# Two-layer trunk: windowed pooling, spatial gate, stick-breaking attention, squared-ReLU MLP

A Trainium2 kernel in Tile, and a series of changes to it. Each change is traced through the code, then its result is given.

The kernel keeps the residual stream as [128 features, 512 tokens] tiles in reversed token order and runs two layers of attention, pooling and gate mixers, output projection and MLP. Each float32 operand of a projection is split into a high and a low float32r part, and `mm3` sums three matmuls per operand pair on the tensor engine into one PSUM bank. The weights in `order` stream from DRAM through `raw`, `wh` and `wl` with two slots each; `prefetch` and `next_w` drain `order` as a first-in, first-out list. Attention walks 32 units: `sticks` makes weights with sigmoids and a product scan, `attend` transposes the previous unit's weights and multiplies them with the values, and `fill` slips projection steps in between. Semaphores and slot waits are generated from tile accesses, so the number of `bufs` per tag and the code order decide what can wait for what.

## The reference

~~~python
import jax, jax.numpy as jnp
from jax import lax
import numpy as np
D_MODEL = 1024
BATCH = 1
SEQ = 1024
DEPTH = 2
MIX_WIDTH = D_MODEL
POOL_WIDTH = D_MODEL // 4
SG_WIDTH = D_MODEL // 4
SB_WIDTH = D_MODEL // 2
POOL_WINDOWS = (2, 4, 8, 16)
N_POOL_GROUPS = len(POOL_WINDOWS)
POOL_GW = POOL_WIDTH // N_POOL_GROUPS
CHUNK = 128
SG_HEADS = 4
SG_HD = SG_WIDTH // SG_HEADS
SB_HD = 64
SB_HEADS = SB_WIDTH // SB_HD
Q_BLOCK = 128
IN_COLS = POOL_WIDTH + 2 * SG_WIDTH + 3 * SB_WIDTH
D_FF = 4 * D_MODEL
EPS = 1e-6
kernel_name = "hybrid_pool_sgmlp_stickbreak_block"
def rms_norm(x, g):
    xf = x.astype(jnp.float32)
    y = xf * lax.rsqrt(jnp.mean(xf * xf, axis=-1, keepdims=True) + EPS)
    return (y * g.astype(jnp.float32)).astype(x.dtype)
def pool_mixer(h, w_grp, scale):
    B, S, _ = h.shape
    hf = h.astype(jnp.float32)
    cs = jnp.cumsum(hf, axis=1)
    t = jnp.arange(S)
    pooled = []
    for gi, w in enumerate(POOL_WINDOWS):
        c = cs[..., gi * POOL_GW:(gi + 1) * POOL_GW]
        lag = jnp.pad(c, ((0, 0), (w, 0), (0, 0)))[:, :S]
        cnt = jnp.minimum(t + 1, w).astype(jnp.float32)[None, :, None]
        pooled.append((c - lag) / cnt)
    d = (jnp.concatenate(pooled, axis=-1) - hf).astype(h.dtype)
    d = d.reshape(B, S, N_POOL_GROUPS, POOL_GW)
    y = jnp.einsum('bsgc,gcd->bsgd', d, w_grp).reshape(B, S, POOL_WIDTH)
    return y * scale
def spatial_gate(z, g_norm, w_s, b_s):
    B, S, _ = z.shape
    u, v = z[..., :SG_WIDTH], z[..., SG_WIDTH:]
    v = rms_norm(v, g_norm)
    v = v.reshape(B, S // CHUNK, CHUNK, SG_HEADS, SG_HD)
    mask = jnp.tril(jnp.ones((CHUNK, CHUNK), dtype=w_s.dtype))
    sv = jnp.einsum('hts,bnshc->bnthc', w_s * mask, v)
    sv = sv + b_s.T[None, None, :, :, None]
    return u * sv.reshape(B, S, SG_WIDTH)
def stick_breaking_attention(q, k, v):
    B, S, _ = q.shape
    nb = S // Q_BLOCK
    q = q.reshape(B, S, SB_HEADS, SB_HD).transpose(0, 2, 1, 3)
    k = k.reshape(B, S, SB_HEADS, SB_HD).transpose(0, 2, 1, 3)
    v = v.reshape(B, S, SB_HEADS, SB_HD).transpose(0, 2, 1, 3)
    qb = q.reshape(B, SB_HEADS, nb, Q_BLOCK, SB_HD).transpose(2, 0, 1, 3, 4)
    inv_sqrt_d = 1.0 / np.sqrt(SB_HD).astype(np.float32)
    tk = jnp.arange(S)
    def block(args):
        i, qi = args
        z = jnp.einsum('bhqd,bhkd->bhqk', qi, k).astype(jnp.float32) * inv_sqrt_d
        tq = i * Q_BLOCK + jnp.arange(Q_BLOCK)
        causal = (tk[None, :] < tq[:, None])[None, None]
        log_beta = jax.nn.log_sigmoid(z)
        log_1m = jnp.where(causal, jax.nn.log_sigmoid(-z), 0.0)
        after = lax.cumsum(log_1m, axis=3, reverse=True) - log_1m
        a = jnp.where(causal, jnp.exp(log_beta + after), 0.0)
        return jnp.einsum('bhqk,bhkd->bhqd', a.astype(v.dtype), v)
    out = lax.map(block, (jnp.arange(nb), qb))
    return out.transpose(1, 0, 3, 2, 4).reshape(B, S, SB_WIDTH)
def setup_inputs(seed: int = 0) -> dict:
    key = jax.random.key(seed)
    ks = jax.random.split(key, 16)
    f32 = jnp.float32
    nrm = lambda k, shape, s: jax.random.normal(k, shape, f32) * s
    return {
        "x": jax.random.normal(ks[0], (BATCH, SEQ, D_MODEL), f32),
        "norm1": 1.0 + nrm(ks[1], (DEPTH, D_MODEL), 0.02),
        "w_in": nrm(ks[2], (DEPTH, D_MODEL, IN_COLS), D_MODEL ** -0.5),
        "pool_w": nrm(ks[3], (DEPTH, N_POOL_GROUPS, POOL_GW, POOL_GW), POOL_GW ** -0.5),
        "pool_scale": 1.0 + nrm(ks[4], (DEPTH, POOL_WIDTH), 0.02),
        "sg_norm": 1.0 + nrm(ks[5], (DEPTH, SG_WIDTH), 0.02),
        "sg_w": nrm(ks[6], (DEPTH, SG_HEADS, CHUNK, CHUNK), 0.5 * CHUNK ** -0.5),
        "sg_b": 1.0 + nrm(ks[7], (DEPTH, SG_HEADS, CHUNK), 0.1),
        "w_out": nrm(ks[8], (DEPTH, MIX_WIDTH, D_MODEL), MIX_WIDTH ** -0.5),
        "norm2": 1.0 + nrm(ks[9], (DEPTH, D_MODEL), 0.02),
        "w_up": nrm(ks[10], (DEPTH, D_MODEL, D_FF), D_MODEL ** -0.5),
        "w_down": nrm(ks[11], (DEPTH, D_FF, D_MODEL), 0.5 * D_FF ** -0.5),
        "final_norm": 1.0 + nrm(ks[12], (D_MODEL,), 0.02),
    }
def reference(x, norm1, w_in, pool_w, pool_scale, sg_norm, sg_w, sg_b, w_out, norm2, w_up, w_down, final_norm):
    c1 = POOL_WIDTH
    c2 = c1 + 2 * SG_WIDTH
    c3 = c2 + SB_WIDTH
    c4 = c3 + SB_WIDTH
    for l in range(DEPTH):
        h = rms_norm(x, norm1[l])
        proj = h @ w_in[l]
        a_in, b_in = proj[..., :c1], proj[..., c1:c2]
        q, k, v = proj[..., c2:c3], proj[..., c3:c4], proj[..., c4:]
        ya = pool_mixer(a_in, pool_w[l], pool_scale[l])
        yb = spatial_gate(jax.nn.gelu(b_in), sg_norm[l], sg_w[l], sg_b[l])
        yc = stick_breaking_attention(q, k, v)
        x = x + jnp.concatenate([ya, yb, yc], axis=-1) @ w_out[l]
        h = rms_norm(x, norm2[l])
        x = x + jnp.square(jax.nn.relu(h @ w_up[l])) @ w_down[l]
    return rms_norm(x, final_norm)
_drawn_inputs = setup_inputs
def setup_inputs(seed=0):
    import zlib
    import numpy as np
    out = dict(_drawn_inputs(seed))
    spreads = {}
    factors = {'norm1': 3.154, 'pool_scale': 6.15, 'sg_norm': 8.0, 'norm2': 4.087, 'final_norm': 2.892}
    for name, (base, spread) in spreads.items():
        noise = np.random.default_rng([zlib.crc32(name.encode()), seed]).standard_normal(out[name].shape)
        drawn = base * np.exp(spread * noise) if base else spread * noise
        out[name] = __import__('jax').numpy.asarray(drawn.astype(out[name].dtype))
    for name, factor in factors.items():
        out[name] = (out[name] * factor).astype(out[name].dtype)
    return out
~~~

## The kernel

This version passes the check below.

~~~python
import concourse.bass as bass
import concourse.tile as tile
from concourse import mybir
from concourse.masks import make_identity
F32 = mybir.dt.float32
F32R = mybir.dt.float32r
AF = mybir.ActivationFunctionType
ALU = mybir.AluOpType
PSUM = bass.MemoryType.PSUM
P = 128
S = 1024
D = 1024
KT = D // P
CH = 512
NB = S // P
DEPTH = 2
NFT = 32
GRP = 4
NS = 4
NA = 8
NBIG = 4
BLK = (15, 11, 7, 3)
def SCHED(fill, spread, vs, p0, v_steps, qk_steps):
    fill[0] = p0 + vs[0:4]
    fill[2] = vs[4:6]
    fill[3] = vs[6:8]
    spread(qk_steps(1), 4, 8)
    spread(v_steps(1) + qk_steps(2), 8, 16)
    spread(qk_steps(3), 16, 24)
MULS = "pv"
EPS = 1e-6
WINDOWS = ((2, 4), (8, 16))
PADW = 16
GELU_A = 0.044715
GELU_B = 1.5957691216057308
ISQ = 0.125
C_N1 = 0
C_N2 = C_N1 + DEPTH * KT
C_NF = C_N2 + DEPTH * KT
C_PS = C_NF + KT
C_IC = C_PS + DEPTH * 2
C_END = C_IC + 2 * PADW
def trunk_kernel(tc, xT, w_in, w_out, w_up, w_down, pool_w, sgw, sgb, sgn, cst, outT):
    nc = tc.nc
    per = tc.alloc_tile_pool(name="per", bufs=1) if False else None
    from contextlib import ExitStack
    with ExitStack() as ctx:
        per = ctx.enter_context(tc.tile_pool(name="per", bufs=1))
        pps = ctx.enter_context(tc.tile_pool(name="pps", bufs=1, space=PSUM))
        ident = per.tile([P, P], F32, name="ident")
        make_identity(nc, ident)
        ones = per.tile([P, 2], F32, name="ones")
        nc.vector.memset(ones, 1.0)
        mhalf = per.tile([P, 4], F32, name="mhalf")
        nc.vector.memset(mhalf, -0.5)
        cs = per.tile([P, C_END], F32, name="cs")
        nc.sync.dma_start(cs, cst)
        uid = [0]
        def nm(s):
            uid[0] += 1
            return f"{s}_{uid[0]}"
        def t512(tag, bufs, dt=F32, pool=None):
            return (pool or per).tile([P, CH], dt, tag=tag, name=nm(tag), bufs=bufs)
        def tmp():
            return t512("tmp", 4)
        def psj():
            return pps.tile([P, CH], F32, tag="pj", name=nm("pj"), bufs=2)
        MUL = tuple({"p": nc.gpsimd, "v": nc.vector}[e] for e in MULS)
        misc = [None]
        def psm():
            return misc[0]()
        xh, xl, rbc, rst = {}, {}, {}, {}
        acc = {}
        def split(hi, lo, src):
            nc.scalar.copy(hi, src)
            nc.vector.tensor_sub(lo, src, hi.bitcast(F32))
        def put_x(k, c, src, gain):
            g = cs[:, gain + k : gain + k + 1]
            h = t512("xh", 16, F32R)
            nc.scalar.activation(h, src, AF.Copy, scale=g)
            lo = t512("xl", 16, F32R)
            nc.vector.scalar_tensor_tensor(
                out=lo, in0=src, scalar=g, in1=h.bitcast(F32), op0=ALU.mult, op1=ALU.subtract
            )
            xh[k, c], xl[k, c] = h, lo
        def add_sq(k, c, src, two=None):
            if k == 0:
                acc[c] = []
            new = len(acc[c]) <= int(two is not None)
            if new:
                acc[c].append(t512("th", 2, F32, two) if acc[c] else t512("rbc", 3))
            a = acc[c][k % len(acc[c])]
            sq = a if new else tmp()
            if two is None or k % 2:
                nc.scalar.activation(sq, src, AF.Square)
            else:
                nc.gpsimd.tensor_mul(sq, src, src)
            if not new:
                (nc.vector if two is not None and k % 2 else nc.gpsimd).tensor_add(a, a, sq)
        def rms(c):
            ps = psm()
            n = len(acc[c])
            for b in range(4):
                for i, a in enumerate(acc[c]):
                    nc.tensor.matmul(
                        ps[:, 2 * b : 2 * b + 2], a[:, b * P : (b + 1) * P], ones, start=i == 0, stop=i == n - 1
                    )
            r = per.tile([P, 4], F32, tag="rst", name=nm("rst"), bufs=4)
            nc.vector.tensor_scalar(
                out=r, in0=ps[:, 0:8].rearrange("p (b two) -> p b two", two=2)[:, :, 0],
                scalar1=1.0 / D, scalar2=EPS, op0=ALU.mult, op1=ALU.add,
            )
            nc.gpsimd.tensor_tensor(out=r, in0=r, in1=mhalf, op=ALU.pow)
            pb = psm()
            for b in range(4):
                nc.tensor.matmul(pb[:, b * P : (b + 1) * P], r[:, b : b + 1].broadcast_to([P, P]), ident, start=True, stop=True)
            bc = t512("rbc", 3)
            nc.scalar.copy(bc, pb)
            rst[c], rbc[c] = r, bc
        def load_w(src, pool=None, tag="w", bufs=2):
            raw = per.tile([P, D], F32, tag="raw", name=nm("raw"), bufs=2)
            nc.sync.dma_start(raw, src)
            pool = pool or per
            h = pool.tile([P, D], F32R, tag=tag + "h", name=nm(tag + "h"), bufs=bufs)
            lo = pool.tile([P, D], F32R, tag=tag + "l", name=nm(tag + "l"), bufs=bufs)
            split(h, lo, raw)
            return h, lo
        def mm3(ps, wx, first, last):
            n = len(wx)
            for i, ((ah, al), (bh, bl)) in enumerate(wx):
                nc.tensor.matmul(ps, ah, bh, start=first and i == 0, stop=False)
                nc.tensor.matmul(ps, ah, bl, start=False, stop=False)
                nc.tensor.matmul(ps, al, bh, start=False, stop=last and i == n - 1)
        def proj(w, c):
            ps = psj()
            mm3(
                ps,
                [((w[0][:, k * P : (k + 1) * P], w[1][:, k * P : (k + 1) * P]), (xh[k, c], xl[k, c])) for k in range(KT)],
                True, True,
            )
            return ps
        def proj_tok(w2, c, o, out):
            for k in range(KT):
                xs_ = tuple(t[k, c][:, o * P : (o + 1) * P] for t in (xh, xl))
                ws_ = tuple(t[:, (k % 4) * 256 : (k % 4 + 1) * 256] for t in w2[k // 4])
                mm3(out, [(xs_, ws_)], k == 0, k == KT - 1)
        def tok_steps(w2, start, evac):
            bank = []
            def step(c, o):
                if o == 0:
                    start(c)
                if o % 2 == 0:
                    bank.append(psj())
                out = bank[-1][:, (o % 2) * 256 : (o % 2) * 256 + 256]
                proj_tok(w2, c, o, out)
                evac(c, o, out)
                if (c, o) == (0, 3):
                    prefetch()
            return [lambda c=c, o=o: step(c, o) for c in (1, 0) for o in range(4)]
        xd = ctx.enter_context(tc.tile_pool(name="xd", bufs=1, space=bass.MemoryType.DRAM))
        xres = {}
        for k in range(KT):
            for c in (1, 0):
                xres[0, k, c] = xT[k * P : (k + 1) * P, c * CH : (c + 1) * CH]
                xres[1, k, c] = xd.tile([P, CH], F32, tag=f"xd{k}{c}", name=f"xd_{k}_{c}")
        order = []
        for l in range(DEPTH):
            order += [w_in[l, i] for i in (4, 0, 12, 13, 5, 1, 14, 15, 6, 2, 7, 3, 8, 9, 16, 17, 10, 11)]
            order += [w_out[l, i] for i in (4, 5, 6, 7, 0, 1, 2, 3)]
            order += [w_up[l, i] for i in range(NFT)]
        ready = []
        def prefetch():
            if order:
                ready.append(load_w(order.pop(0)))
        def next_w(ahead=True):
            if not ready:
                prefetch()
            w = ready.pop(0)
            if ahead:
                prefetch()
            return w
        def next_two():
            return [next_w(False), next_w(False)]
        for l in range(DEPTH):
            yp = tc.tile_pool(name=f"yp{l}", bufs=1, side="right", reuse_waits="tile")
            yp_ = yp.__enter__()
            yatt = {}
            arp = tc.tile_pool(name=f"ar{l}", bufs=1, side="right", reuse_waits="tile")
            ar = arp.__enter__()
            with (
                tc.tile_pool(name=f"at{l}", bufs=1, reuse_waits="tile") as at,
                tc.tile_pool(name=f"ap{l}", bufs=1, space=PSUM, reuse_waits="tile") as ap,
            ):
                misc[0] = lambda: ap.tile([P, CH], F32, tag="z", name=nm("z"), bufs=3)
                v2, kx, qh, ql = {}, {}, {}, {}
                HI = (slice(0, 64), slice(64, 128))
                LO = (slice(64, 128), slice(0, 64))
                def v_steps(hf):
                    w2 = []
                    def start(c):
                        if not w2:
                            w2.extend(next_two())
                        for pr in (2 * hf, 2 * hf + 1):
                            v2[pr, c] = (at if pr == 3 else ar).tile(
                                [P, 4, 2, P], F32R, tag=("v0", "v1", "v0", "v3")[pr], name=nm("v"), bufs=2
                            )
                    def evac(c, o, ps):
                        for i in range(2):
                            t = v2[2 * hf + i, c]
                            p3 = ps[:, i * P : (i + 1) * P].rearrange("p (h d) -> p h d", h=2)
                            sc = rst[c][:, o : o + 1]
                            nc.scalar.activation(t[:, o, :, 0:64], p3, AF.Copy, scale=sc)
                            nc.vector.scalar_tensor_tensor(
                                out=t[:, o, :, 64:128], in0=p3, scalar=sc,
                                in1=t[:, o, :, 0:64].bitcast(F32), op0=ALU.mult, op1=ALU.subtract,
                            )
                    return tok_steps(w2, start, evac)
                def k_evac(pr, c, ps):
                    t = tmp()
                    nc.vector.tensor_mul(t, ps, rbc[c])
                    for h in range(2):
                        kt = t512(f"kx{pr % 2}", 4, F32R, at if pr % 2 else ar)
                        nc.scalar.copy(kt[HI[h]], t[HI[h]])
                        nc.vector.tensor_sub(kt[LO[h]], t[HI[h]], kt[HI[h]].bitcast(F32))
                        kx[pr, h, c] = kt
                def q_evac(pr, c, ps):
                    t = tmp()
                    nc.vector.tensor_mul(t, ps, rbc[c])
                    qlo = t512("ql", 2, F32R, at)
                    for h in range(2):
                        qt = t512("qh", 4, F32R, at)
                        nc.scalar.copy(qt[HI[h]], t[HI[h]])
                        nc.gpsimd.tensor_scalar(
                            out=qt[LO[h]], in0=t[HI[h]], scalar1=1.0, scalar2=0.0, op0=ALU.mult, op1=ALU.add
                        )
                        nc.vector.tensor_sub(qlo[HI[h]], t[HI[h]], qt[HI[h]].bitcast(F32))
                        qh[pr, h, c] = qt
                    ql[pr, c] = qlo
                def qk_steps(pr):
                    w = []
                    def step(c, evac, new):
                        if new:
                            w.append(next_w())
                        evac(pr, c, proj(w[-1], c))
                    return [
                        lambda c=c, evac=evac: step(c, evac, c == 1) for evac in (k_evac, q_evac) for c in (1, 0)
                    ]
                def sticks(pr, h, i):
                    c, o = divmod(i, 4)
                    qs = slice(o * P, (o + 1) * P)
                    prev, res = None, {}
                    for kc in ((0, 1) if c == 0 else (1,)):
                        lo = o * P if kc == c else 0
                        w = CH - lo
                        z = ap.tile([P, CH], F32, tag="z", name=nm("z"), bufs=3)
                        kt = kx[pr, h, kc]
                        nc.tensor.matmul(z[:, 0:w], qh[pr, h, c][:, qs], kt[:, lo:CH], start=True, stop=False)
                        nc.tensor.matmul(z[:, 0:w], ql[pr, c][HI[h], qs], kt[HI[h], lo:CH], start=False, stop=True)
                        s = t512("s", NS, F32, at)
                        a = t512("a", NA, F32, at)
                        nc.scalar.activation(s[:, lo:CH], z[:, 0:w], AF.Sigmoid, scale=-ISQ)
                        nc.scalar.activation(a[:, lo:CH], z[:, 0:w], AF.Sigmoid, scale=ISQ)
                        if prev is None:
                            for t, fill in ((s, 1.0), (a, 0.0)):
                                nc.gpsimd.affine_select(
                                    out=t[:, lo : lo + P], in_=t[:, lo : lo + P], pattern=[[1, P]],
                                    compare_op=ALU.is_gt, fill=fill, base=0, channel_multiplier=-1,
                                )
                        else:
                            nc.gpsimd.tensor_mul(a[:, 0:1], a[:, 0:1], prev[:, CH - 1 : CH])
                        sl = s[:, lo:CH]
                        nc.vector.tensor_tensor_scan(
                            sl, sl, sl, 1.0 if prev is None else prev[:, CH - 1 : CH], ALU.mult, ALU.bypass
                        )
                        eng = MUL[turn[0] % len(MUL)]
                        turn[0] += 1
                        eng.tensor_mul(a[:, lo + 1 : CH], a[:, lo + 1 : CH], s[:, lo : CH - 1])
                        prev = s
                        res[kc] = a
                    return res
                def attend(pr, c, j, h, aw):
                    po = ap.tile([P, CH], F32, tag="av", name=nm("av"), bufs=1)
                    kbs = [2 * j + 1, 2 * j] + list(range(2 * j + 2, NB))
                    for u in range(0, len(kbs), 2):
                        pt = ap.tile([P, CH], F32, tag="t", name=nm("t"), bufs=2)
                        wd, spans = 0, []
                        for kb in kbs[u : u + 2]:
                            b0 = wd
                            for qq in range(2):
                                if kb < 2 * j + qq:
                                    continue
                                kc, ko = divmod(kb, 4)
                                nc.tensor.transpose(pt[:, wd : wd + P], aw[qq][kc][:, ko * P : (ko + 1) * P], ident)
                                wd += P
                            spans.append((kb, b0, wd))
                        th = t512("th", 2, F32R, at)
                        nc.scalar.copy(th[:, 0:wd], pt[:, 0:wd])
                        tl = t512("tl", 2, F32R, at)
                        nc.vector.tensor_sub(tl[:, 0:wd], pt[:, 0:wd], th[:, 0:wd].bitcast(F32))
                        for kb, b0, b1 in spans:
                            vv = v2[pr, kb // 4][:, kb % 4, h, :]
                            out = po[:, 0 : b1 - b0]
                            nc.tensor.matmul(out, vv, th[:, b0:b1], start=kb == kbs[0], stop=False)
                            nc.tensor.matmul(out, vv, tl[:, b0:b1], start=False, stop=kb == kbs[-1])
                    if (pr, c) not in yatt:
                        yatt[pr, c] = t512("y", 8, F32, yp_)
                    ysl = slice((j % 2) * 256, (j % 2) * 256 + 256)
                    yt = at.tile([P, 256], F32, tag="yt", name=nm("yt"), bufs=2)
                    nc.scalar.copy(yt[HI[h]], po[LO[h], 0:256])
                    nc.vector.tensor_add(yatt[pr, c][HI[h], ysl], po[HI[h], 0:256], yt[HI[h]])
                turn = [0]
                xs = {}
                def load_x(c, ks):
                    for k in ks:
                        xs[k, c] = t512(*(("a", NA) if len(xs) % 12 < 8 else ("s", NS)), F32, at)
                        nc.sync.dma_start(xs[k, c], xres[0, k, c])
                def use_x(c):
                    for k in range(KT):
                        put_x(k, c, xs[k, c], C_N1)
                    for k in range(KT):
                        add_sq(k, c, xs[k, c], at)
                if l == 0:
                    load_x(1, range(1))
                    prefetch()
                    load_x(1, range(1, 4))
                    prefetch()
                    load_x(1, range(4, 8))
                    use_x(1)
                    load_x(0, range(8))
                wkq = next_two()
                pkq = [psj(), psj()]
                for k in range(KT):
                    for w, ps in zip(wkq, pkq):
                        mm3(ps, [(tuple(t[:, k * P : (k + 1) * P] for t in w), (xh[k, 1], xl[k, 1]))], k == 0, k == KT - 1)
                rms(1)
                if l == 0:
                    use_x(0)
                rms(0)
                k_evac(0, 1, pkq[0])
                q_evac(0, 1, pkq[1])
                units = [(pr, c, j, h) for pr in range(4) for c, j in ((1, 3), (1, 2), (0, 1), (0, 0)) for h in range(2)]
                fill = {}
                def spread(steps, lo, hi):
                    cost = [BLK[units[n][2]] for n in range(lo, hi)]
                    done, tot = 0, 0
                    for n in range(lo, hi):
                        tot += cost[n - lo]
                        upto = -(-len(steps) * tot // sum(cost))
                        fill.setdefault(n, []).extend(steps[done:upto])
                        done = upto
                vs = v_steps(0)
                def p0_step(i):
                    (k_evac, q_evac)[i](0, 0, proj(wkq[i], 0))
                    prefetch()
                p0 = [lambda: p0_step(0), lambda: p0_step(1)]
                SCHED(fill, spread, vs, p0, v_steps, qk_steps)
                pend = None
                for n, (pr, c, j, h) in enumerate(units):
                    aw = [sticks(pr, h, 2 * j + e) for e in range(2)]
                    if pend is not None:
                        attend(*pend)
                    for f in fill.get(n, ()):
                        f()
                    pend = (pr, c, j, h, aw)
                attend(*pend)
            arp.__exit__(None, None, None)
            pop = tc.tile_pool(name=f"po{l}", bufs=1, space=PSUM, reuse_waits="tile")
            pop_ = pop.__enter__()
            def pso():
                return pop_.tile([P, CH], F32, tag="po", name=nm("po"), bufs=4)
            def psg():
                return pop_.tile([P, CH], F32, tag="pg", name=nm("pg"), bufs=2)
            misc[0] = psg
            yq = tc.tile_pool(name=f"yq{l}", bufs=1, side="right", reuse_waits="tile")
            yq_ = yq.__enter__()
            yh, yl = {}, {}
            def split_y(half):
                for k in range(4):
                    for c in (1, 0):
                        if half == 1:
                            src = yatt[k, c]
                        elif k < 2:
                            src = pa[k][:, c * CH : (c + 1) * CH]
                        else:
                            src = xu[k - 2, c]
                        h, lo = t512("yh", 8, F32R, yq_), t512("yl", 8, F32R, yq_)
                        split(h, lo, src)
                        yh[4 * half + k, c], yl[4 * half + k, c] = h, lo
            def out_proj(half, evac):
                for mp in range(4):
                    w = next_w()
                    for me in range(2):
                        m = 2 * mp + me
                        for c in (1, 0):
                            ps = pso()
                            mm3(
                                ps,
                                [
                                    (
                                        tuple(t[:, (me * 4 + k) * P : (me * 4 + k + 1) * P] for t in w),
                                        (yh[4 * half + k, c], yl[4 * half + k, c]),
                                    )
                                    for k in range(4)
                                ],
                                True, True,
                            )
                            evac(m, c, ps)
            x1 = {}
            def first(m, c, ps):
                xr = tmp()
                nc.sync.dma_start(xr, xres[l, m, c])
                x1[m, c] = t512("xh", 16)
                nc.vector.tensor_add(x1[m, c], ps, xr)
            with tc.tile_pool(name=f"mx{l}", bufs=1, reuse_waits="tile") as mx:
                def big(dt=F32):
                    return mx.tile([P, S + PADW], dt, tag="big", name=nm("big"), bufs=NBIG)
                pa, xg, xu = [], {}, {}
                for i in range(2):
                    w = next_w()
                    a = yq_.tile([P, S + PADW], F32, tag="pa", name=nm("pa"), bufs=2)
                    nc.vector.memset(a[:, S : S + PADW], 0.0)
                    for c in (1, 0):
                        ps = proj(w, c)
                        nc.vector.tensor_mul(a[:, c * CH : (c + 1) * CH], ps, rbc[c])
                    pa.append(a)
                w2 = []
                def gstart(c):
                    if not w2:
                        w2.extend(next_two())
                    xg[c] = yq_.tile([P, S], F32, tag="xg", name=nm("xg"), bufs=2)
                def gevac(c, o, ps):
                    nc.scalar.activation(xg[c][:, o * 256 : (o + 1) * 256], ps, AF.Copy, scale=rst[c][:, o : o + 1])
                for f in tok_steps(w2, gstart, gevac):
                    f()
                for pr in range(2):
                    w = next_w()
                    for c in (1, 0):
                        ps = proj(w, c)
                        xu[pr, c] = t512("xu", 4, F32, yq_)
                        nc.vector.tensor_mul(xu[pr, c], ps, rbc[c])
                pw = tmp()[:, 0:256].rearrange("p (i d) -> p i d", i=2)
                nc.gpsimd.memset(pw, 0.0)
                for g in range(4):
                    r = slice((g % 2) * 64, (g % 2) * 64 + 64)
                    nc.sync.dma_start(pw[r, g // 2, r], pool_w[l, g])
                pwh = mx.tile([P, 2, P], F32R, name="pwh")
                nc.scalar.copy(pwh, pw)
                pwl = mx.tile([P, 2, P], F32R, name="pwl")
                nc.vector.tensor_sub(pwl, pw, pwh.bitcast(F32))
                for i in range(2):
                    a = pa[i]
                    cur, ln, wdw = a, S + PADW, 1
                    sums = {}
                    while wdw < WINDOWS[i][1]:
                        rows = slice(64, 128) if 2 * wdw == WINDOWS[i][1] else slice(0, 128)
                        nx = big()
                        ln -= wdw
                        nc.gpsimd.tensor_add(nx[rows, 0:ln], cur[rows, 0:ln], cur[rows, wdw : wdw + ln])
                        cur = nx
                        wdw *= 2
                        sums[wdw] = cur
                    E0 = S - PADW
                    for e in range(2):
                        rows = slice(64 * e, 64 * e + 64)
                        win = WINDOWS[i][e]
                        sm = sums[win]
                        ic = cs[rows, C_IC + i * PADW : C_IC + (i + 1) * PADW]
                        nc.vector.tensor_mul(sm[rows, E0:S], sm[rows, E0:S], ic)
                        nc.vector.tensor_sub(a[rows, E0:S], sm[rows, E0:S], a[rows, E0:S])
                        nc.vector.scalar_tensor_tensor(
                            out=a[rows, 0:E0], in0=sm[rows, 0:E0], scalar=1.0 / win, in1=a[rows, 0:E0],
                            op0=ALU.mult, op1=ALU.subtract,
                        )
                    dh = big(F32R)
                    nc.scalar.copy(dh[:, 0:S], a[:, 0:S])
                    dl = big(F32R)
                    nc.vector.tensor_sub(dl[:, 0:S], a[:, 0:S], dh[:, 0:S].bitcast(F32))
                    psc = cs[:, C_PS + 2 * l + i : C_PS + 2 * l + i + 1]
                    for c in (1, 0):
                        csl = slice(c * CH, (c + 1) * CH)
                        ps = psg()
                        mm3(ps, [((pwh[:, i, :], pwl[:, i, :]), (dh[:, csl], dl[:, csl]))], True, True)
                        nc.scalar.activation(a[:, csl], ps, AF.Copy, scale=psc)
                sw = tmp().rearrange("p (h t) -> p h t", h=4)
                nc.sync.dma_start(sw, sgw[l])
                nc.gpsimd.affine_select(
                    out=sw, in_=sw, pattern=[[0, 4], [-1, P]], compare_op=ALU.is_ge, fill=0.0,
                    base=0, channel_multiplier=1,
                )
                swh = mx.tile([P, 4, P], F32R, name="swh")
                nc.scalar.copy(swh, sw)
                swl = mx.tile([P, 4, P], F32R, name="swl")
                nc.vector.tensor_sub(swl, sw, swh.bitcast(F32))
                sb = mx.tile([P, 2, P], F32, name="sb")
                nc.sync.dma_start(sb, sgb[l])
                gn = mx.tile([P, 256], F32, name="gn")
                nc.sync.dma_start(gn, sgn[l].partition_broadcast(P))
                def gelu(dst, src, t):
                    nc.gpsimd.tensor_mul(t, src, src)
                    nc.gpsimd.tensor_scalar(out=t, in0=t, scalar1=GELU_A, scalar2=1.0, op0=ALU.mult, op1=ALU.add)
                    nc.gpsimd.tensor_mul(t, t, src)
                    nc.scalar.activation(t, t, AF.Sigmoid, scale=GELU_B)
                    nc.vector.tensor_mul(dst, src, t)
                for c in (1, 0):
                    x = xg[c]
                    t = big()[:, 0:S]
                    gelu(x, x, t)
                    ss = mx.tile([P, 4], F32, tag="ss", name=nm("ss"), bufs=2)
                    for o in range(4):
                        nc.scalar.activation(
                            t[:, o * 256 : (o + 1) * 256], x[:, o * 256 : (o + 1) * 256], AF.Square,
                            accum_out=ss[:, o : o + 1],
                        )
                    nc.vector.tensor_scalar(out=ss, in0=ss, scalar1=1.0 / 256, scalar2=EPS, op0=ALU.mult, op1=ALU.add)
                    nc.gpsimd.tensor_tensor(out=ss, in0=ss, in1=mhalf, op=ALU.pow)
                    for o in range(4):
                        sl = slice(o * 256, (o + 1) * 256)
                        nc.vector.scalar_tensor_tensor(
                            out=x[:, sl], in0=x[:, sl], scalar=ss[:, o : o + 1], in1=gn, op0=ALU.mult, op1=ALU.mult
                        )
                    vh = big(F32R)
                    nc.scalar.copy(vh[:, 0:S], x)
                    vl = big(F32R)
                    nc.vector.tensor_sub(vl[:, 0:S], x, vh[:, 0:S].bitcast(F32))
                    for pr in range(2):
                        u = xu[pr, c]
                        gelu(u, u, t512("gt", 3, F32, mx))
                        g = t512("gt", 3, F32, mx)
                        for b2 in range(2):
                            ps = psg()
                            for e in range(2):
                                o = 2 * b2 + e
                                vs = slice(o * 256 + pr * P, o * 256 + pr * P + P)
                                rhs = tuple(
                                    w_[:, 2 * pr : 2 * pr + 2, :].rearrange("p h t -> p (h t)") for w_ in (swh, swl)
                                )
                                mm3(ps[:, 256 * e : 256 * e + 256], [((vh[:, vs], vl[:, vs]), rhs)], True, True)
                            p4 = ps.rearrange("p (b h t) -> p b h t", b=2, h=2)
                            for h in range(2):
                                rows = slice(64 * h, 64 * h + 64)
                                nc.vector.tensor_add(
                                    g[rows, 256 * b2 : 256 * b2 + 256].rearrange("p (b t) -> p b t", b=2),
                                    p4[rows, :, h, :],
                                    sb[rows, pr, :].unsqueeze(1).broadcast_to([64, 2, P]),
                                )
                        nc.gpsimd.tensor_mul(u, u, g)
                split_y(1)
                out_proj(1, first)
            xap = tc.tile_pool(name=f"xa{l}", bufs=1, reuse_waits="tile")
            xap_ = xap.__enter__()
            xa = {}
            def second(m, c, ps):
                xa[m, c] = t512("xa", 16, F32, xap_)
                nc.vector.tensor_add(xa[m, c], ps, x1[m, c])
                put_x(m, c, xa[m, c], C_N2 + l * KT)
                add_sq(m, c, xa[m, c])
            split_y(0)
            out_proj(0, second)
            yq.__exit__(None, None, None)
            yp.__exit__(None, None, None)
            misc[0] = psg
            with tc.tile_pool(name=f"ml{l}", bufs=1, reuse_waits="tile") as ml:
                for c in (1, 0):
                    rms(c)
                for g in range(NFT // GRP):
                    last = g == NFT // GRP - 1
                    ah, al = {}, {}
                    for f in range(GRP):
                        w = next_w()
                        for c in (1, 0):
                            ps = proj(w, c)
                            r = tmp()
                            nc.vector.scalar_tensor_tensor(
                                out=r, in0=ps, scalar=0.0, in1=rbc[c], op0=ALU.max, op1=ALU.mult
                            )
                            h = t512("ah", 8, F32R, ml)
                            nc.scalar.activation(h, r, AF.Square)
                            nc.gpsimd.tensor_mul(r, r, r)
                            lo = t512("al", 8, F32R, ml)
                            nc.vector.tensor_sub(lo, r, h.bitcast(F32))
                            ah[f, c], al[f, c] = h, lo
                    wd = [load_w(w_down[l, g * GRP + f], ml, "d", 4) for f in range(GRP)]
                    mcs = [(m, c) for m in range(KT) for c in (1, 0)]
                    if last and l == DEPTH - 1:
                        mcs = [(m, c) for c in (1, 0) for m in range(KT)]
                    for m, c in mcs:
                        ps = pso()
                        msl = slice(m * P, (m + 1) * P)
                        mm3(
                            ps,
                            [((wd[f][0][:, msl], wd[f][1][:, msl]), (ah[f, c], al[f, c])) for f in range(GRP)],
                            True, True,
                        )
                        nc.vector.tensor_add(xa[m, c], ps, xa[m, c])
                        if last:
                            if l < DEPTH - 1:
                                put_x(m, c, xa[m, c], C_N1 + (l + 1) * KT)
                                nc.sync.dma_start(xres[l + 1, m, c], xa[m, c])
                            add_sq(m, c, xa[m, c])
                            if l == DEPTH - 1 and m == KT - 1:
                                rms(c)
                                for k in range(KT):
                                    o = tmp()
                                    nc.vector.scalar_tensor_tensor(
                                        out=o, in0=xa[k, c], scalar=cs[:, C_NF + k : C_NF + k + 1], in1=rbc[c],
                                        op0=ALU.mult, op1=ALU.mult,
                                    )
                                    nc.sync.dma_start(outT[k * P : (k + 1) * P, c * CH : (c + 1) * CH], o)
            xap.__exit__(None, None, None)
            pop.__exit__(None, None, None)
def _layout(i):
    import numpy as np
    f = lambda a: np.ascontiguousarray(a)
    x = i["x"]
    w_in = i["w_in"]
    L = w_in.shape[0]
    def mtiles(w):
        r, c = w.shape[1:]
        return w.reshape(L, r // P, P, c // P, P).transpose(0, 3, 2, 1, 4).reshape(L, c // P, P, r)
    def vtiles(w):
        c = w.shape[2]
        return w.reshape(L, 2, 4, P, c // 256, 256).transpose(0, 4, 1, 3, 2, 5).reshape(L, c // 128, P, 1024)
    out = {}
    out["xT"] = f(x[0, ::-1].T)
    out["w_in"] = f(np.concatenate([
        mtiles(w_in[:, :, 768:1280]),
        mtiles(w_in[:, :, 1280:1792]),
        mtiles(w_in[:, :, 0:256]),
        mtiles(w_in[:, :, 256:512]),
        vtiles(w_in[:, :, 1792:2304]),
        vtiles(w_in[:, :, 512:768]),
    ], axis=1))
    wo = i["w_out"].reshape(L, 2, 4, P, 4, 2, P)
    out["w_out"] = f(wo.transpose(0, 1, 4, 3, 5, 2, 6).reshape(L, 8, P, 1024))
    out["w_up"] = f(mtiles(i["w_up"]))
    out["w_down"] = f(i["w_down"].reshape(L, NFT, P, D))
    out["pool_w"] = f(i["pool_w"])
    out["sgw"] = f(i["sg_w"][:, :, ::-1, ::-1].transpose(0, 3, 1, 2))
    sgb = i["sg_b"][:, :, ::-1].reshape(L, 2, 2, 1, P)
    out["sgb"] = f(np.broadcast_to(sgb, (L, 2, 2, 64, P)).transpose(0, 2, 3, 1, 4).reshape(L, P, 2, P))
    out["sgn"] = f(i["sg_norm"])
    col = lambda a: a.reshape(-1, P).T
    ic = np.empty((P, 2, PADW), np.float32)
    t = np.arange(PADW)[::-1] + 1
    for a in range(2):
        for e in range(2):
            ic[64 * e : 64 * e + 64, a] = 1.0 / np.minimum(t, WINDOWS[a][e])
    out["cst"] = f(np.concatenate([
        col(i["norm1"]), col(i["norm2"]), col(i["final_norm"]), col(i["pool_scale"]), ic.reshape(P, -1),
    ], axis=1))
    return out
def kernel(**inputs):
    import numpy as np
    import concourse.bacc as bacc
    from concourse.bass_utils import run_bass_kernel_spmd
    arrs = _layout({k: np.asarray(v) for k, v in inputs.items()})
    nc = bacc.Bacc("TRN2", target_bir_lowering=False, num_devices=1)
    arrays, args = {}, []
    for name, a in arrs.items():
        arrays[f"in_{name}"] = a
        args.append(nc.dram_tensor(f"in_{name}", a.shape, mybir.dt.from_np(a.dtype), kind="ExternalInput").ap())
    args.append(nc.dram_tensor("out_T", (D, S), F32, kind="ExternalOutput").ap())
    with tile.TileContext(nc) as tc:
        trunk_kernel(tc, *args)
    r = run_bass_kernel_spmd(nc, [arrays], core_ids=[0])
    return r.results[0]["out_T"].T[::-1][None].copy()
~~~

## The check

Each version is built for the chip and then run in the instruction-level simulator with its race detector on. The run must end, and the outputs must be finite and agree with the reference within bounds. A version can fail by a data race (a PSUM bank conflict among them), a semaphore race, a deadlock, NaN or inf, wrong values, a read of memory that it has not written, or a refusal by the build. The simulator fills memory that was never written with NaN and refuses most reads of bytes that still belong to an earlier tile. Tile gives a tile its slot at its first write; tiles of one tag take their slots in the order in which the code first writes them, while other ready work may be reordered; a deadlock over slots is found when the kernel is built.

## Change 1, to the kernel above

~~~diff
--- before.py
+++ after.py
@@ -165,7 +165,7 @@
                 xres[1, k, c] = xd.tile([P, CH], F32, tag=f"xd{k}{c}", name=f"xd_{k}_{c}")
         order = []
         for l in range(DEPTH):
-            order += [w_in[l, i] for i in (4, 0, 12, 13, 5, 1, 14, 15, 6, 2, 7, 3, 8, 9, 16, 17, 10, 11)]
+            order += [w_in[l, i] for i in (4, 0, 12, 13, 5, 1, 6, 2, 14, 15, 7, 3, 8, 9, 16, 17, 10, 11)]
             order += [w_out[l, i] for i in (4, 5, 6, 7, 0, 1, 2, 3)]
             order += [w_up[l, i] for i in range(NFT)]
         ready = []
@@ -660,7 +660,7 @@
         arrays[f"in_{name}"] = a
         args.append(nc.dram_tensor(f"in_{name}", a.shape, mybir.dt.from_np(a.dtype), kind="ExternalInput").ap())
     args.append(nc.dram_tensor("out_T", (D, S), F32, kind="ExternalOutput").ap())
-    with tile.TileContext(nc) as tc:
+    with tile.TileContext(nc, schedule_with_timeline_sim=True) as tc:
         trunk_kernel(tc, *args)
     r = run_bass_kernel_spmd(nc, [arrays], core_ids=[0])
     return r.results[0]["out_T"].T[::-1][None].copy()
~~~

The change moves `w_in` tiles 6 and 2 ahead of tiles 14 and 15 in `order`, leaves `SCHED` unchanged, and builds the kernel with `schedule_with_timeline_sim=True`. Two things are to be checked: whether each `next_w` and `next_two` call in `v_steps(1)` and `qk_steps(2)` pops the weight tiles its step computes with, and whether every tile still finds a free slot under the new scheduling option.

`ready` is first in, first out, so the n-th pop returns the n-th entry of `order`, whenever `prefetch()` ran. In layer 0 `wkq` takes 4 and 0, `v_steps(0)` takes 12 and 13, and `qk_steps(1)` takes 5 and 1. `SCHED` keeps `spread(v_steps(1) + qk_steps(2), 8, 16)`, so the next consumer is `start` in `v_steps(1)`. Its `next_two()` returns 6 and 2, and the `next_w()` calls of `qk_steps(2)` return 14 and 15.

`_layout` puts q at 0 to 3, k at 4 to 7 and v at 12 to 15. So `v2[2, c]` and `v2[3, c]` are projected with key and query weights, and `kx` and `qh` of pair 2 with value weights.

Every weight tile is `[P, D]` in `raw`, `wh` and `wl`, so the swap changes no slot request, and each tag keeps its code order under the option. No shape refuses the wrong tile and all values stay finite. Heads 4 to 7 are wrong in both layers, and `w_out` carries that into every output feature.

Verdict: it gives wrong values.

Result: the version gave wrong values.

~~~text
output 0 (1, 1024, 1024): relative error 2.861e-01 (under 2e-2 is asked for); farthest at (0, 539, 10): 0.8141162395477295 for -4.0523834228515625
~~~

## Change 2, to the kernel above

This one passes the check and is taken as given; a later change starts from it.

~~~diff
--- before.py
+++ after.py
@@ -327,7 +327,7 @@
                     load_x(1, range(4, 8))
                     use_x(1)
                     load_x(0, range(8))
-                wkq = next_two()
+                wkq = [ready.pop(0) if ready else next_w() for _ in range(2)]
                 pkq = [psj(), psj()]
                 for k in range(KT):
                     for w, ps in zip(wkq, pkq):
@@ -349,10 +349,10 @@
                         fill.setdefault(n, []).extend(steps[done:upto])
                         done = upto
                 vs = v_steps(0)
-                def p0_step(i):
-                    (k_evac, q_evac)[i](0, 0, proj(wkq[i], 0))
-                    prefetch()
-                p0 = [lambda: p0_step(0), lambda: p0_step(1)]
+                p0 = [
+                    lambda: k_evac(0, 0, proj(wkq[0], 0)),
+                    lambda: q_evac(0, 0, proj(wkq[1], 0)),
+                ]
                 SCHED(fill, spread, vs, p0, v_steps, qk_steps)
                 pend = None
                 for n, (pr, c, j, h) in enumerate(units):
~~~

## Change 3, to the kernel above

~~~diff
--- before.py
+++ after.py
@@ -25,9 +25,13 @@
     fill[2] = vs[4:6]
     fill[3] = vs[6:8]
     spread(qk_steps(1), 4, 8)
-    spread(v_steps(1) + qk_steps(2), 8, 16)
-    spread(qk_steps(3), 16, 24)
-MULS = "pv"
+    spread(qk_steps(2), 8, 16)
+    vs = v_steps(1)
+    fill[15] += vs[0:2]
+    fill[16] = vs[2:4]
+    spread(vs[4:8], 17, 20)
+    spread(qk_steps(3), 19, 24)
+MULS = "p"
 EPS = 1e-6
 WINDOWS = ((2, 4), (8, 16))
 PADW = 16
@@ -165,7 +169,7 @@
                 xres[1, k, c] = xd.tile([P, CH], F32, tag=f"xd{k}{c}", name=f"xd_{k}_{c}")
         order = []
         for l in range(DEPTH):
-            order += [w_in[l, i] for i in (4, 0, 12, 13, 5, 1, 14, 15, 6, 2, 7, 3, 8, 9, 16, 17, 10, 11)]
+            order += [w_in[l, i] for i in (4, 0, 12, 13, 5, 1, 6, 2, 14, 15, 7, 3, 8, 9, 16, 17, 10, 11)]
             order += [w_out[l, i] for i in (4, 5, 6, 7, 0, 1, 2, 3)]
             order += [w_up[l, i] for i in range(NFT)]
         ready = []
@@ -328,7 +332,7 @@
                     use_x(1)
                     load_x(0, range(8))
                 wkq = next_two()
-                pkq = [psj(), psj()]
+                pkq = [ap.tile([P, CH], F32, tag="z", name=nm("z"), bufs=3) for _ in range(2)]
                 for k in range(KT):
                     for w, ps in zip(wkq, pkq):
                         mm3(ps, [(tuple(t[:, k * P : (k + 1) * P] for t in w), (xh[k, 1], xl[k, 1]))], k == 0, k == KT - 1)
@@ -371,6 +375,8 @@
             def psg():
                 return pop_.tile([P, CH], F32, tag="pg", name=nm("pg"), bufs=2)
             misc[0] = psg
+            gq = tc.tile_pool(name=f"gq{l}", bufs=1, side="right", reuse_waits="tile")
+            gq_ = gq.__enter__()
             yq = tc.tile_pool(name=f"yq{l}", bufs=1, side="right", reuse_waits="tile")
             yq_ = yq.__enter__()
             yh, yl = {}, {}
@@ -417,7 +423,7 @@
                 pa, xg, xu = [], {}, {}
                 for i in range(2):
                     w = next_w()
-                    a = yq_.tile([P, S + PADW], F32, tag="pa", name=nm("pa"), bufs=2)
+                    a = gq_.tile([P, S + PADW], F32, tag="pa", name=nm("pa"), bufs=2)
                     nc.vector.memset(a[:, S : S + PADW], 0.0)
                     for c in (1, 0):
                         ps = proj(w, c)
@@ -427,7 +433,7 @@
                 def gstart(c):
                     if not w2:
                         w2.extend(next_two())
-                    xg[c] = yq_.tile([P, S], F32, tag="xg", name=nm("xg"), bufs=2)
+                    xg[c] = gq_.tile([P, S], F32, tag="xg", name=nm("xg"), bufs=2)
                 def gevac(c, o, ps):
                     nc.scalar.activation(xg[c][:, o * 256 : (o + 1) * 256], ps, AF.Copy, scale=rst[c][:, o : o + 1])
                 for f in tok_steps(w2, gstart, gevac):
@@ -436,7 +442,7 @@
                     w = next_w()
                     for c in (1, 0):
                         ps = proj(w, c)
-                        xu[pr, c] = t512("xu", 4, F32, yq_)
+                        xu[pr, c] = t512("xu", 4, F32, gq_)
                         nc.vector.tensor_mul(xu[pr, c], ps, rbc[c])
                 pw = tmp()[:, 0:256].rearrange("p (i d) -> p i d", i=2)
                 nc.gpsimd.memset(pw, 0.0)
@@ -557,6 +563,7 @@
             split_y(0)
             out_proj(0, second)
             yq.__exit__(None, None, None)
+            gq.__exit__(None, None, None)
             yp.__exit__(None, None, None)
             misc[0] = psg
             with tc.tile_pool(name=f"ml{l}", bufs=1, reuse_waits="tile") as ml:
@@ -660,7 +667,7 @@
         arrays[f"in_{name}"] = a
         args.append(nc.dram_tensor(f"in_{name}", a.shape, mybir.dt.from_np(a.dtype), kind="ExternalInput").ap())
     args.append(nc.dram_tensor("out_T", (D, S), F32, kind="ExternalOutput").ap())
-    with tile.TileContext(nc) as tc:
+    with tile.TileContext(nc, schedule_with_timeline_sim=True) as tc:
         trunk_kernel(tc, *args)
     r = run_bass_kernel_spmd(nc, [arrays], core_ids=[0])
     return r.results[0]["out_T"].T[::-1][None].copy()
~~~

The change moves `v_steps(1)` behind `qk_steps(2)` with `order` to match, puts `pkq` in tag `z`, moves `pa`, `xg` and `xu` to a new pool `gq`, sends `MULS` to gpsimd, and enables `schedule_with_timeline_sim`. Two things are to be checked: whether `rms` finds `z` slots while `pkq` holds two of three, and whether every `v2` tile is popped from the right weights and written before its `attend`.

`pkq` takes two of three `z` slots until `k_evac(0, 1, pkq[0])` and `q_evac(0, 1, pkq[1])`, after both `rms` calls. Each `rms` takes a `ps`, released when `nc.vector.tensor_scalar` has read it, and a `pb`, released by `nc.scalar.copy(bc, pb)`. Neither reader touches `pkq`. The four tiles pass one after another through the third slot, and the two evacuations then free the rest for `sticks`.

`qk_steps(2)` falls in units 8 to 14 and pops 6 and 2. `vs[0:2]` is appended to `fill[15]`, where its first step pops 14 and 15. `qk_steps(3)` starts in `fill[19]`, behind `vs[7]`, and pops 7 and 3. These match the new `order`. `q_evac(2, 0)` in `fill[14]` waits for `qh` and `ql` tiles read by unit 15, whose `sticks` takes only `z`, `s` and `a` and needs nothing from it.

`v2[2, 1]` is complete after `fill[16]`, and `attend` of unit 16 runs at n = 17. `v2[2, 0]` is complete at n = 19; its first reader, unit 20, is attended at n = 21. Pair 3 begins at unit 24. The `v0` slots come from pair 0, last attended at n = 8.

Verdict: it passes the check.

Result: the version passed the check.

## Change 4, to the kernel above

~~~diff
--- before.py
+++ after.py
@@ -660,7 +660,7 @@
         arrays[f"in_{name}"] = a
         args.append(nc.dram_tensor(f"in_{name}", a.shape, mybir.dt.from_np(a.dtype), kind="ExternalInput").ap())
     args.append(nc.dram_tensor("out_T", (D, S), F32, kind="ExternalOutput").ap())
-    with tile.TileContext(nc) as tc:
+    with tile.TileContext(nc, schedule_with_timeline_sim=True) as tc:
         trunk_kernel(tc, *args)
     r = run_bass_kernel_spmd(nc, [arrays], core_ids=[0])
     return r.results[0]["out_T"].T[::-1][None].copy()
~~~

The change builds the same kernel code with `schedule_with_timeline_sim=True` passed to `TileContext`. Two things are to be checked: whether every tile of the tightly buffered tags, such as `wh`, `wl`, `pj`, `z` and `a`, still gets a slot whose release does not depend on that tile, and whether accesses to bytes reused across the `reuse_waits="tile"` pools stay ordered under the new schedule.

Each `prefetch` load follows the last reader of the `wh` and `wl` slot it takes: in `p0_step` after `proj(wkq[i], 0)`, in `tok_steps` after step (0, 3), and in `next_w` after the tile two places earlier in `order` has been projected. `pkq` is evacuated before `p0` asks for a bank, and later `pj` banks within their step or pair of steps. A `z` tile of `sticks` ends with its two sigmoids, and one of `rms` with its one read. A unit takes at most four `a` slots while `pend` holds at most four of eight; older ones ended in an earlier `attend`.

These waits all point to earlier code, and a tag's first writes keep code order, so no schedule closes a circle over them. `q_evac(3, 0)` in `fill[22]` does wait for `qh` and `ql` read by unit 23, but that unit's `sticks` takes only `z`, `s` and `a` and needs nothing from it.

Pools exit after their last reader in code, such as `arp.__exit__` after the last `attend`. Releases depend on all accessors, and semaphore waits are assigned after instructions are ordered, so reused bytes stay guarded.

Verdict: it passes the check.

Result: the version passed the check.

## Change 5, on top of change 3

~~~diff
--- before.py
+++ after.py
@@ -332,7 +332,7 @@
                     use_x(1)
                     load_x(0, range(8))
                 wkq = next_two()
-                pkq = [ap.tile([P, CH], F32, tag="z", name=nm("z"), bufs=3) for _ in range(2)]
+                pkq = [psj(), psj()]
                 for k in range(KT):
                     for w, ps in zip(wkq, pkq):
                         mm3(ps, [(tuple(t[:, k * P : (k + 1) * P] for t in w), (xh[k, 1], xl[k, 1]))], k == 0, k == KT - 1)
@@ -432,8 +432,8 @@
                 w2 = []
                 def gstart(c):
                     if not w2:
-                        w2.extend(next_two())
-                    xg[c] = gq_.tile([P, S], F32, tag="xg", name=nm("xg"), bufs=2)
+                        w2.extend((next_w(), next_w()))
+                    xg[c] = yq_.tile([P, S], F32, tag="xg", name=nm("xg"), bufs=2)
                 def gevac(c, o, ps):
                     nc.scalar.activation(xg[c][:, o * 256 : (o + 1) * 256], ps, AF.Copy, scale=rst[c][:, o : o + 1])
                 for f in tok_steps(w2, gstart, gevac):
@@ -442,7 +442,7 @@
                     w = next_w()
                     for c in (1, 0):
                         ps = proj(w, c)
-                        xu[pr, c] = t512("xu", 4, F32, gq_)
+                        xu[pr, c] = t512("xu", 4, F32, yq_)
                         nc.vector.tensor_mul(xu[pr, c], ps, rbc[c])
                 pw = tmp()[:, 0:256].rearrange("p (i d) -> p i d", i=2)
                 nc.gpsimd.memset(pw, 0.0)
~~~

The change returns `pkq` to `psj()`, returns `xg` and `xu` to pool `yq_`, and has `gstart` take its weights with two `next_w()` calls that prefetch ahead. Two things are to be checked: whether the deeper `ready` queue leaves every `wh`, `wl` and `raw` slot releasable and the popping order intact, and whether `xg` and `xu` fit in `yq_` and keep their bytes until their last readers.

`order` is drained first in, first out, so `gstart` still gets 16 and 17, the `xu` loop 10 and 11, and `out_proj` the `w_out` tiles. The second `next_w()` in `gstart` requests tile 10 while 16 and 17 own both `wh` and both `wl` slots. Its `raw` fills, and its split waits for the last `tok_steps` step, which needs nothing of tile 10. From the `xu` loop on, `ready` holds two tiles after each `next_w()` while `order` lasts: one owns the other `wh` slot, one waits in `raw` for the popped tile's projections, which never wait for it. `w_down` loads follow those projections in code. `next_two()` then pops 4 and 0 of layer 1 and empties `ready`.

`xg` needs 2 × 4 KiB and `xu` 4 × 2 KiB per partition. `gq` and `yq` are entered together and exited together, so their sum is unchanged. `xg` is last read for `vl`, and `xu` in `split_y(0)`, both before `yq.__exit__`. `pkq` holds both `pj` banks only until `k_evac(0, 1, pkq[0])` and `q_evac(0, 1, pkq[1])`, before `p0` needs one.

Verdict: it passes the check.

Result: the version passed the check.

## Change 6, on top of change 3

~~~diff
--- before.py
+++ after.py
@@ -32,6 +32,8 @@
     spread(vs[4:8], 17, 20)
     spread(qk_steps(3), 19, 24)
 MULS = "p"
+TAIL = ((1, 0, 512), (0, 0, 256), (0, 256, 256))
+OUT_POOL = (2, 5, 6)
 EPS = 1e-6
 WINDOWS = ((2, 4), (8, 16))
 PADW = 16
@@ -57,6 +59,8 @@
         nc.vector.memset(ones, 1.0)
         mhalf = per.tile([P, 4], F32, name="mhalf")
         nc.vector.memset(mhalf, -0.5)
+        warm = per.tile([P, 2], F32, name="warm")
+        nc.scalar.activation(warm, ones, AF.Sigmoid)
         cs = per.tile([P, C_END], F32, name="cs")
         nc.sync.dma_start(cs, cst)
         uid = [0]
@@ -101,26 +105,35 @@
                 nc.gpsimd.tensor_mul(sq, src, src)
             if not new:
                 (nc.vector if two is not None and k % 2 else nc.gpsimd).tensor_add(a, a, sq)
-        def rms(c):
+        def rms_col(c):
+            rst[c] = inv_rms([[a[:, b * P : (b + 1) * P] for a in acc[c]] for b in range(4)])
+        def inv_rms(blocks):
             ps = psm()
-            n = len(acc[c])
-            for b in range(4):
-                for i, a in enumerate(acc[c]):
-                    nc.tensor.matmul(
-                        ps[:, 2 * b : 2 * b + 2], a[:, b * P : (b + 1) * P], ones, start=i == 0, stop=i == n - 1
-                    )
+            n = len(blocks)
+            for b, parts in enumerate(blocks):
+                for i, a in enumerate(parts):
+                    nc.tensor.matmul(ps[:, 2 * b : 2 * b + 2], a, ones, start=i == 0, stop=i == len(parts) - 1)
             r = per.tile([P, 4], F32, tag="rst", name=nm("rst"), bufs=4)
             nc.vector.tensor_scalar(
-                out=r, in0=ps[:, 0:8].rearrange("p (b two) -> p b two", two=2)[:, :, 0],
+                out=r[:, 0:n], in0=ps[:, 0 : 2 * n].rearrange("p (b two) -> p b two", two=2)[:, :, 0],
                 scalar1=1.0 / D, scalar2=EPS, op0=ALU.mult, op1=ALU.add,
             )
-            nc.gpsimd.tensor_tensor(out=r, in0=r, in1=mhalf, op=ALU.pow)
+            nc.gpsimd.tensor_tensor(out=r[:, 0:n], in0=r[:, 0:n], in1=mhalf[:, 0:n], op=ALU.pow)
+            return r
+        def rms_row(c):
+            rbc[c] = bcast(rst[c], 4)
+        def bcast(r, n):
             pb = psm()
-            for b in range(4):
+            for b in range(n):
                 nc.tensor.matmul(pb[:, b * P : (b + 1) * P], r[:, b : b + 1].broadcast_to([P, P]), ident, start=True, stop=True)
             bc = t512("rbc", 3)
-            nc.scalar.copy(bc, pb)
-            rst[c], rbc[c] = r, bc
+            nc.scalar.copy(bc[:, 0 : n * P], pb[:, 0 : n * P])
+            return bc
+        def rms(*cs_):
+            for c in cs_:
+                rms_col(c)
+            for c in cs_:
+                rms_row(c)
         def load_w(src, pool=None, tag="w", bufs=2):
             raw = per.tile([P, D], F32, tag="raw", name=nm("raw"), bufs=2)
             nc.sync.dma_start(raw, src)
@@ -135,8 +148,8 @@
                 nc.tensor.matmul(ps, ah, bh, start=first and i == 0, stop=False)
                 nc.tensor.matmul(ps, ah, bl, start=False, stop=False)
                 nc.tensor.matmul(ps, al, bh, start=False, stop=last and i == n - 1)
-        def proj(w, c):
-            ps = psj()
+        def proj(w, c, bank=None):
+            ps = (bank or psj)()
             mm3(
                 ps,
                 [((w[0][:, k * P : (k + 1) * P], w[1][:, k * P : (k + 1) * P]), (xh[k, c], xl[k, c])) for k in range(KT)],
@@ -336,10 +349,12 @@
                 for k in range(KT):
                     for w, ps in zip(wkq, pkq):
                         mm3(ps, [(tuple(t[:, k * P : (k + 1) * P] for t in w), (xh[k, 1], xl[k, 1]))], k == 0, k == KT - 1)
-                rms(1)
                 if l == 0:
+                    rms(1)
                     use_x(0)
-                rms(0)
+                    rms(0)
+                else:
+                    rms(1, 0)
                 k_evac(0, 1, pkq[0])
                 q_evac(0, 1, pkq[1])
                 units = [(pr, c, j, h) for pr in range(4) for c, j in ((1, 3), (1, 2), (0, 1), (0, 0)) for h in range(2)]
@@ -566,9 +581,28 @@
             gq.__exit__(None, None, None)
             yp.__exit__(None, None, None)
             misc[0] = psg
+            def finish(c, t, n, parts):
+                nb = n // P
+                bc = bcast(inv_rms([[a[:, b * P : (b + 1) * P] for a in parts] for b in range(nb)]), nb)[:, 0:n]
+                per_dma = CH // n
+                for k0 in range(0, KT, per_dma):
+                    o = t512("xh", 16)
+                    for e in range(per_dma):
+                        k = k0 + e
+                        x = xa[k, c][:, t : t + n]
+                        oe = o[:, e * n : (e + 1) * n]
+                        g = cs[:, C_NF + k : C_NF + k + 1]
+                        if k % 8 in OUT_POOL:
+                            nc.gpsimd.tensor_scalar(out=oe, in0=x, scalar1=g, scalar2=0.0, op0=ALU.mult, op1=ALU.add)
+                            nc.gpsimd.tensor_mul(oe, oe, bc)
+                        else:
+                            nc.vector.scalar_tensor_tensor(out=oe, in0=x, scalar=g, in1=bc, op0=ALU.mult, op1=ALU.mult)
+                    dst = outT[k0 * P : (k0 + per_dma) * P, c * CH + t : c * CH + t + n]
+                    (nc.sync, nc.scalar)[k0 // per_dma % 2].dma_start(
+                        dst.rearrange("(k p) t -> p k t", p=P), o.rearrange("p (k t) -> p k t", k=per_dma)
+                    )
             with tc.tile_pool(name=f"ml{l}", bufs=1, reuse_waits="tile") as ml:
-                for c in (1, 0):
-                    rms(c)
+                rms(1, 0)
                 for g in range(NFT // GRP):
                     last = g == NFT // GRP - 1
                     ah, al = {}, {}
~~~

The change splits `rms` into column and row passes, runs both chunks together in several places, adds a `warm` activation, and defines `finish`, `TAIL`, `OUT_POOL` and a `bank` argument not yet used. Two things are to be checked: whether three `rbc` slots suffice for both accumulators and both broadcasts in `rms(1, 0)`, and whether its four `z` tiles find slots while `pkq` is held in the second layer.

Before `rms(1, 0)` two `rbc` slots hold the accumulators `acc[1]` and `acc[0]`. The earlier broadcasts were last read by the `xu` multiplies, or by the last up-projection of layer 0, both earlier code, so the third slot is free for the broadcast of chunk 1. `rms_col(1)` and `rms_col(0)` put both accumulators through the `ones` matmuls before `rms_row(1)` starts. The broadcast of chunk 0 therefore takes an accumulator's slot whose last reader is already behind it. Three slots carry the four tiles.

In the second layer `pkq` holds two of three `z` slots, and the call makes `ps`, `ps`, `pb`, `pb`. Each `ps` ends with `nc.vector.tensor_scalar`, which writes its own `rst` tile of four, and each `pb` with `nc.scalar.copy`. None reads `pkq`, so all four pass in turn through the third slot, and `k_evac` and `q_evac` then free `pkq`.

With four blocks, `r[:, 0:n]`, `ps[:, 0 : 2 * n]` and `bc[:, 0 : n * P]` cover the full former ranges. `warm` reads only `ones`, and `finish` is not called.

Verdict: it passes the check.

Result: the version passed the check.

## Change 7, on top of change 6

~~~diff
--- before.py
+++ after.py
@@ -208,7 +208,7 @@
                 tc.tile_pool(name=f"at{l}", bufs=1, reuse_waits="tile") as at,
                 tc.tile_pool(name=f"ap{l}", bufs=1, space=PSUM, reuse_waits="tile") as ap,
             ):
-                misc[0] = lambda: ap.tile([P, CH], F32, tag="z", name=nm("z"), bufs=3)
+                misc[0] = lambda: ap.tile([P, CH], F32, tag="t", name=nm("t"), bufs=2)
                 v2, kx, qh, ql = {}, {}, {}, {}
                 HI = (slice(0, 64), slice(64, 128))
                 LO = (slice(64, 128), slice(0, 64))
@@ -609,7 +609,7 @@
                     for f in range(GRP):
                         w = next_w()
                         for c in (1, 0):
-                            ps = proj(w, c)
+                            ps = proj(w, c, pso if (g, f) == (0, 1) else None)
                             r = tmp()
                             nc.vector.scalar_tensor_tensor(
                                 out=r, in0=ps, scalar=0.0, in1=rbc[c], op0=ALU.max, op1=ALU.mult
@@ -621,32 +621,34 @@
                             nc.vector.tensor_sub(lo, r, h.bitcast(F32))
                             ah[f, c], al[f, c] = h, lo
                     wd = [load_w(w_down[l, g * GRP + f], ml, "d", 4) for f in range(GRP)]
-                    mcs = [(m, c) for m in range(KT) for c in (1, 0)]
                     if last and l == DEPTH - 1:
-                        mcs = [(m, c) for c in (1, 0) for m in range(KT)]
-                    for m, c in mcs:
-                        ps = pso()
+                        mcs = [(m, c, t, n) for c, t, n in TAIL for m in range(KT)]
+                    else:
+                        mcs = [(m, c, 0, CH) for m in range(KT) for c in (1, 0)]
+                    for m, c, t, n in mcs:
+                        ps = pso()[:, 0:n]
                         msl = slice(m * P, (m + 1) * P)
+                        ts = slice(t, t + n)
                         mm3(
                             ps,
-                            [((wd[f][0][:, msl], wd[f][1][:, msl]), (ah[f, c], al[f, c])) for f in range(GRP)],
+                            [((wd[f][0][:, msl], wd[f][1][:, msl]), (ah[f, c][:, ts], al[f, c][:, ts])) for f in range(GRP)],
                             True, True,
                         )
-                        nc.vector.tensor_add(xa[m, c], ps, xa[m, c])
-                        if last:
-                            if l < DEPTH - 1:
-                                put_x(m, c, xa[m, c], C_N1 + (l + 1) * KT)
-                                nc.sync.dma_start(xres[l + 1, m, c], xa[m, c])
-                            add_sq(m, c, xa[m, c])
-                            if l == DEPTH - 1 and m == KT - 1:
-                                rms(c)
-                                for k in range(KT):
-                                    o = tmp()
-                                    nc.vector.scalar_tensor_tensor(
-                                        out=o, in0=xa[k, c], scalar=cs[:, C_NF + k : C_NF + k + 1], in1=rbc[c],
-                                        op0=ALU.mult, op1=ALU.mult,
-                                    )
-                                    nc.sync.dma_start(outT[k * P : (k + 1) * P, c * CH : (c + 1) * CH], o)
+                        x = xa[m, c][:, ts]
+                        nc.vector.tensor_add(x, ps, x)
+                        if last and l < DEPTH - 1:
+                            put_x(m, c, x, C_N1 + (l + 1) * KT)
+                            nc.sync.dma_start(xres[l + 1, m, c], x)
+                            add_sq(m, c, x)
+                        elif last:
+                            sq = t512("xl", 16, F32)[:, 0:n]
+                            nc.scalar.activation(sq, x, AF.Square)
+                            if m == 0:
+                                sums = sq
+                            elif m < KT - 1:
+                                nc.gpsimd.tensor_add(sums, sums, sq)
+                            else:
+                                finish(c, t, n, (sums, sq))
             xap.__exit__(None, None, None)
             pop.__exit__(None, None, None)
 def _layout(i):
~~~

The change moves the attention `misc` tiles to tag `t`, gives one up-projection `pso` banks, and ends the last layer in `TAIL` pieces that call `finish`. Two things are to be checked: whether the `xl` and `xh` slots taken for `sq` and `o` are released by their earlier readers, and whether each `finish` sums all eight squares over its columns and writes the matching part of `outT`.

The `xl` and `xh` tiles written by `second` are last read by the up-projection matmuls, and those of the last group stand before `mcs`. The three `TAIL` pieces take 8 `xl` tiles each for `sq`. Sixteen slots serve the first two pieces; the third reuses those of the first, already read by `nc.gpsimd.tensor_add` and by the matmuls of its `finish`. `o` takes 8 + 4 + 4 = 16 `xh` tiles, one per slot.

In each piece m = 0 sets `sums`, m = 1 to 6 are added, and m = 7 enters as the second part. The matmul group thus sums 8 × 128 = 1024 rows, matching `1.0 / D`. All eight `x` slices are updated before `finish`. Columns 512–1023, 0–255 and 256–511 cover `outT`. With n = 256, `o` holds tile `k0 + e` at `e * n`, the layout of the rearranged `dst`.

GpSimd, barred from PSUM by the Trainium skill (PSUM — Partial Sum Buffer), reads only SBUF tiles here. The four `misc` tiles pass through two `t` banks before the first `attend`.

Verdict: it passes the check.

Result: the version passed the check.

## Change 8, on top of change 2

~~~diff
--- before.py
+++ after.py
@@ -17,11 +17,12 @@
 NFT = 32
 GRP = 4
 NS = 4
-NA = 8
+NA = 7
 NBIG = 4
 BLK = (15, 11, 7, 3)
 def SCHED(fill, spread, vs, p0, v_steps, qk_steps):
-    fill[0] = p0 + vs[0:4]
+    fill[0] = p0[0:1] + vs[0:4]
+    fill[1] = p0[1:2]
     fill[2] = vs[4:6]
     fill[3] = vs[6:8]
     spread(qk_steps(1), 4, 8)
@@ -154,8 +155,6 @@
                 out = bank[-1][:, (o % 2) * 256 : (o % 2) * 256 + 256]
                 proj_tok(w2, c, o, out)
                 evac(c, o, out)
-                if (c, o) == (0, 3):
-                    prefetch()
             return [lambda c=c, o=o: step(c, o) for c in (1, 0) for o in range(4)]
         xd = ctx.enter_context(tc.tile_pool(name="xd", bufs=1, space=bass.MemoryType.DRAM))
         xres = {}
@@ -199,7 +198,7 @@
                     w2 = []
                     def start(c):
                         if not w2:
-                            w2.extend(next_two())
+                            w2.extend((next_w(), next_w()))
                         for pr in (2 * hf, 2 * hf + 1):
                             v2[pr, c] = (at if pr == 3 else ar).tile(
                                 [P, 4, 2, P], F32R, tag=("v0", "v1", "v0", "v3")[pr], name=nm("v"), bufs=2
@@ -312,7 +311,7 @@
                 xs = {}
                 def load_x(c, ks):
                     for k in ks:
-                        xs[k, c] = t512(*(("a", NA) if len(xs) % 12 < 8 else ("s", NS)), F32, at)
+                        xs[k, c] = t512(*(("a", NA) if len(xs) % 11 < 7 else ("s", NS)), F32, at)
                         nc.sync.dma_start(xs[k, c], xres[0, k, c])
                 def use_x(c):
                     for k in range(KT):
@@ -357,10 +356,10 @@
                 pend = None
                 for n, (pr, c, j, h) in enumerate(units):
                     aw = [sticks(pr, h, 2 * j + e) for e in range(2)]
+                    for f in fill.get(n, ()):
+                        f()
                     if pend is not None:
                         attend(*pend)
-                    for f in fill.get(n, ()):
-                        f()
                     pend = (pr, c, j, h, aw)
                 attend(*pend)
             arp.__exit__(None, None, None)
@@ -426,7 +425,7 @@
                 w2 = []
                 def gstart(c):
                     if not w2:
-                        w2.extend(next_two())
+                        w2.extend((next_w(), next_w()))
                     xg[c] = yq_.tile([P, S], F32, tag="xg", name=nm("xg"), bufs=2)
                 def gevac(c, o, ps):
                     nc.scalar.activation(xg[c][:, o * 256 : (o + 1) * 256], ps, AF.Copy, scale=rst[c][:, o : o + 1])
~~~

The change moves the second `p0` step to `fill[1]`, runs fills before `attend`, cuts `NA` to 7, replaces `next_two()` by two `next_w()` calls in `v_steps` and `gstart`, and removes the `prefetch()` in `tok_steps`. Two things are to be checked: whether `wkq[1]` frees its `wh` and `wl` slots without waiting on `pj` banks of `v` steps, and whether seven `a` slots suffice while `pend` holds four.

In layer 0 `wkq` pops tiles 4 and 0, which fill both `wh` and both `wl` slots. In `fill[0]`, `proj(wkq[0], 0)` frees one. The first `vs` step calls `next_w()` twice: the first loads 12 into the free slot and requests 13, the second pops 13 and requests 5. Tile 13 finds the slots held by 12, which `vs` reads to its last step, and by `wkq[1]`.

`proj_tok` needs `w2[1]`, tile 13, from k = 4. Steps `vs[0:4]` open two `psj()` banks with matmuls on tile 12, and `pj` has two slots. `proj(wkq[1], 0)` in `fill[1]` asks for the third bank. It waits for a `v` bank, that bank for tile 13, tile 13 for the slot of `wkq[1]`, and that slot for this `proj`. The circle closes.

Units 0 and 1 have c = 1 and hold two `a` tiles each, four of seven. From unit 5 an eighth waits for the pending `attend`, which takes no `a` slot: a delay only. The build already stops on the first circle.

Verdict: it deadlocks.

Result: the version deadlocked.

~~~text
DeadlockException: Deadlock detected!
Tile wh_102_428 (needed by I-430, InstTensorCopy from kernel.py::76) is waiting for a slot of tag 'wh' of pool 'per' (bufs=2); all of that tag's slots are held by wh_99_422, wh_9_118.
Tile pj_117_580 (needed by I-581, InstMatmult from kernel.py::132) is waiting for a slot of tag 'pj' of pool 'pps' (bufs=2); all of that tag's slots are held by pj_109_440, pj_110_497.
Tile raw_169_892 (needed by I-893, InstDMACopy from kernel.py::123) is waiting for a slot of tag 'raw' of pool 'per' (bufs=2); all of that tag's slots are held by raw_101_426, raw_104_432.
Tile th_151_822 (needed by I-823, InstTensorCopy from kernel.py::296) is waiting for a slot of tag 'th' of pool 'at0' (bufs=2); all of that tag's slots are held by th_124_621, th_139_723.
[cut]
~~~
